# A change to a kernel

A Trainium2 kernel in raw Bass. Each change is traced through the code before it is run; then its result is given, and at the end why.

## The inputs

From the reference program:

~~~python
D_MODEL = 1024
BATCH = 1
SEQ = 512
DEPTH = 2
CHUNK = 64
Q_BLOCK = 128
ROPE_THETA = 10000.0
EPS = 1e-6
NEG_INF = -1e30
A_HEADS = 8
A_KV_HEADS = 2
A_HEAD_DIM = 64
A_WINDOW = 128
A_WIN_CHUNKS = A_WINDOW // CHUNK
MLA_HEADS = 8
MLA_Q_RANK = 256
MLA_KV_RANK = 128
MLA_NOPE = 64
MLA_ROPE = 32
MLA_V = 64
FOX_HEADS = 8
FOX_HEAD_DIM = 64
N_BRANCH = 3
BRANCH_WIDTH = 512
P_HEADS = 8
P_NKEYS = 128
P_EXPERTS = P_NKEYS * P_NKEYS
P_DKEY = 128
P_HALF = P_DKEY // 2
P_TOPK = 16
P_TOKEN_BLOCK = 128
IN_SIZES = (A_HEADS * A_HEAD_DIM, A_KV_HEADS * A_HEAD_DIM, A_KV_HEADS * A_HEAD_DIM,
            MLA_Q_RANK, MLA_KV_RANK, MLA_ROPE,
            FOX_HEADS * FOX_HEAD_DIM, FOX_HEADS * FOX_HEAD_DIM, FOX_HEADS * FOX_HEAD_DIM, FOX_HEADS,
            N_BRANCH * D_MODEL)
IN_COLS = sum(IN_SIZES)
kernel_name = "hybrid_chunk_causal_swa_mla_fox_peer"
~~~

The reference program's inputs, by name, type and shape:

~~~text
x: float32 [1, 512, 1024]
c: float32 [1, 1024]
w_ada: float32 [2, 1024, 6144]
b_ada: float32 [2, 6144]
norm1_g: float32 [2, 1024]
norm2_g: float32 [2, 1024]
w_in: float32 [2, 1024, 5800]
b_gate: float32 [2, 3072]
b_forget: float32 [2, 8]
swa_sink: float32 [2, 8]
swa_qnorm: float32 [2, 64]
swa_knorm: float32 [2, 64]
mla_q_norm: float32 [2, 256]
mla_w_q_up: float32 [2, 256, 768]
mla_kv_norm: float32 [2, 128]
mla_w_kv_up: float32 [2, 128, 1024]
mla_qnorm: float32 [2, 96]
mla_knorm: float32 [2, 96]
fox_qnorm: float32 [2, 64]
fox_knorm: float32 [2, 64]
w_branch: float32 [2, 3, 512, 1024]
w_out: float32 [2, 1024, 1024]
peer_w_q: float32 [2, 1024, 1024]
peer_sub_keys: float32 [2, 2, 128, 64]
peer_u: float32 [2, 16384, 1024]
peer_v: float32 [2, 16384, 1024]
~~~

## The kernel

This version passes the check below. Parts that the changes do not touch are left out, as marked.

~~~python
from contextlib import ExitStack
import numpy as np
import concourse.bass as bass
from concourse import mybir
F32 = mybir.dt.float32
F32R = mybir.dt.float32r
BF16 = mybir.dt.bfloat16
U32 = mybir.dt.uint32
ALU = mybir.AluOpType
ACT = mybir.ActivationFunctionType
AX = mybir.AxisListType
ds = bass.ds
LAYERS = 2
D = 1024
T = 512
KT = D // 128
TT = T // 128
HEADS = 8
PAIRS = HEADS // 2
# ... lines 20 to 24 left out
GROUP = 4
TOKENS = 32
# ... lines 27 to 29 left out
TILES = {
# ... lines 31 to 43 left out
STEPS = {"ada": 6, "norm1": 1, "swa_kv": 1, "swa": PAIRS, "mla_c": 1, "mla": PAIRS, "fox": PAIRS,
# ... lines 45 to 64 left out
class Signal:
    def __init__(self, sem, per_step, credit=1):
        self.sem = sem
        self.per_step = per_step
        self.credit = credit
        self.base, n = {}, credit
        for stage in STAGES:
            self.base[stage] = n
            n += STEPS[stage] * per_step.get(stage, 0)
        self.per_layer = n - credit
    def at(self, stage, layer, step, n):
        return layer * self.per_layer + step * self.per_step.get(stage, 0) + (self.base[stage] + n)
# ... lines 77 to 100 left out
def build_trunk(nc, x_t, stream, vecs, consts, tab_u, tab_v, out_t, route_dram, stages=None, layers=LAYERS):
    stages = stages or STAGES
    ctx = ExitStack()
    with ctx:
        def sb(name, shape, dt=F32):
            return ctx.enter_context(nc.sbuf_tensor(name, shape, dt))
        def sem(name):
            return ctx.enter_context(nc.semaphore(name))
        signals = []
        def signal(name, per_step, credit=1):
            signals.append(Signal(sem(name), per_step, credit))
            return signals[-1]
        C = sb("C", [128, CONST_COLS])
        V = sb("V", [128, VEC_COLS])
# ... lines 115 to 129 stand in the diff
            a = arena[:, at[0]:at[0] + cols]
            at[0] += cols
            if dt != F32:
                a = a.bitcast(dt)
            if len(shape) == 1:
# ... lines 135 to 138 left out
        oT = [carve(4 * T, [4, T]) for _ in range(3)]
# ... lines 140 to 149 left out
        probs = carve(2 * T, [2, T])
        pnorm = carve(2 * T, [2, T])
        probsT = carve(2 * T, [2, T])
        stat = carve(64, [64])
        fgt = carve(4 * T, [4, T])
# ... lines 155 to 160 stand in the diff
        q_peer = carve(2 * T, [2, T])
        sval_cur = carve(2 * TT * 2 * 16, [2, TT, 2, 16])
        sidx_cur = carve(2 * TT * 2 * 16, [2, TT, 2, 16], U32)
        rest = carve(8 * 128, [8, 128])
# ... lines 165 to 174 left out
        pickT = carve(3 * T, [3, T])
        keep = at[0]
        route = [carve(128 * TOKENS, [128, TOKENS]) for _ in range(2)]
        oh_i = carve(2 * 4 * 128, [2, 4, 128])
# ... lines 179 to 189 stand in the diff
        def cst(name):
            a, w = CONST[name]
            return C[:, a:a + w]
        def vec(name):
# ... lines 194 to 198 left out
        setup_done = sem("setup_done")
        vecs_loaded = sem("vecs_loaded")
        cond_sigmoid = sem("cond_sigmoid")
        cond_ready = sem("cond_ready")
# ... lines 203 to 209 stand in the diff
        mod_columns = signal("mod_columns", {"ada": 1})
        mod_drained = signal("mod_drained", {"ada": 1})
        squares = signal("squares", {"norm1": KT, "norm2": KT})
        square_sums = signal("square_sums", {"norm1": KT, "norm2": KT})
# ... lines 214 to 248 left out
        Q = 2 * TOKENS // 4
        onehots = signal("onehots", {"route": Q})
        route_product = signal("route_product", {"route": Q})
        route_copied = signal("route_copied", {"route": Q})
        route_stored = [signal(f"route_stored{b}", {"route": 16}, credit=0) for b in range(2)]
        route_free = [signal(f"route_free{b}", {"route": 1}) for b in range(2)]
        route_loaded = signal("route_loaded", {"dense": 16}, credit=0)
# ... lines 256 to 270 stand in the diff
            return [s for s in STAGES if s in stages_]
        nstage = len(stages)
        def enter(eng, stage, layer):
            eng.wait_ge(boundary, (layer * nstage + stages.index(stage)) * 4 + 1)
# ... lines 275 to 277 left out
        def tile(stage, layer, step, n):
            slots = TILES[stage][1]
            slot, turn = slots[n], slots[:n + 1].count(slots[n])
            loaded = tile_loaded[slot]
            return W[:, slot, :], loaded.sem, loaded.at(stage, layer, step, 16 * turn)
        def earlier(signal, stage, layer, step, n, depth):
            return signal.at(stage, layer, step, max(n - depth + 1, 0))
        def proj_wait(eng, stage, layer, step, n):
            if stage == "mla" and n < 4:
                eng.wait_ge(proj_ready.sem, proj_ready.at(stage, layer, step, n + 1))
            elif stage == "mla_c" and n == 3:
                eng.wait_ge(proj_ready.sem, proj_ready.at(stage, layer, step, 1))
            else:
                t = {"mla": 0, "mla_c": min(n, 3)}.get(stage, n)
                eng.wait_ge(tile_used.sem, tile_used.at(stage, layer, step, t + 1))
# ... lines 293 to 313 left out
        block = ctx.enter_context(nc.Block())
        @block.sync
        def _(sp):
            sp.dma_start(C[:], consts).then_inc(consts_loaded, 16)
            sp.dma_start(xT[:], x_t).then_inc(x_loaded, 16)
            with sp.Fori(0, layers) as layer:
                sp.dma_start(V[:], vecs[layer]).then_inc(vecs_loaded, 16)
                tenant = {}
                count = 0
                for stage in [s for s in stages if s in TILES]:
                    steps, slots = TILES[stage]
                    before = [tenant[s] for s in slots if s in tenant]
                    if before:
                        sp.wait_ge(tile_used.sem, layer * tile_used.per_layer + (max(before) + 1))
                        sp.sem_inc(held, 1)
                    with sp.Fori(0, steps) as step:
# ... lines 330 to 336 stand in the diff
                                src = tab[layer * KEYS + step * GROUP + n % GROUP]
# ... lines 338 to 344 stand in the diff
            sp.dma_start(out_t, xT[:]).then_inc(out_stored, 16)
            sp.wait_ge(out_stored, 16)
        @block.tensor
        def _(pe):
            mm = nc.tensor.matmul
            def product3(out, w, a, first, last):
                mm(out, w[0], a[0], start=first, stop=False)
                mm(out, w[0], a[1], start=False, stop=False)
                return mm(out, w[1], a[0], start=False, stop=last)
            def load_wait(stage, layer, step, n):
                w, loaded, value = tile(stage, layer, step, n)
                pe.wait_ge(loaded, value)
                return w
            def project(out, w, act, width=128, off=0, pitch=128, kts=KT):
                for k in range(kts):
                    last = mm(out, w[:, k * pitch + off:k * pitch + off + width], act[:, k, :],
                              start=(k == 0), stop=(k == kts - 1))
                return last
# ... lines 363 to 369 left out
            def proj_bank(stage, layer, step, n):
                pe.wait_ge(proj_drained.sem, earlier(proj_drained, stage, layer, step, n, 2))
                return P0[n % 2]
            def norm_sums(stage, layer, step, u):
                tiles_, parts, _, _, _, ones, rot = norms(stage)[u]
                first = sum(len(x[0]) for x in norms(stage)[:u])
                for i, n in enumerate(tiles_):
# ... lines 377 to 379 left out
                    elif i == 0:
                        pe.wait_ge(proj_rstd.sem, proj_rstd.at(stage, layer, step, u))
                    last = mm(NS[0:parts, :], ones[0:parts, 0:parts], sq[0:parts, (first + i) % 2, :],
                              start=(i == 0), stop=(i == len(tiles_) - 1))
                last.then_inc(proj_sums.sem, 1)
            def norm_rotate(stage, layer, step, u):
                tiles_, parts, _, _, _, _, rot = norms(stage)[u]
# ... lines 387 to 389 left out
            def values(stage, layer, step, n, w, act, off, pitch, kts, src=0):
                bank = proj_bank(stage, layer, step, n)
                for t in range(TT):
                    for k in range(kts):
                        last = mm(bank[:, t * 128:(t + 1) * 128], act[:, src + k, t * 128:(t + 1) * 128],
                                  w[:, k * pitch + off:k * pitch + off + 128], start=(k == 0), stop=(k == kts - 1))
                last.then_inc(tile_used.sem, 1)
            def attention(stage, layer, step):
# ... lines 398 to 400 left out
                def scores(u):
                    e, i = units[u]
                    rows, q, k = head(stage, e)
                    tiles_ = key_tiles(stage, i)
                    width = len(tiles_) * 128
                    pe.wait_ge(probs_ready.sem, earlier(probs_ready, stage, layer, step, u, 2))
                    if stage == "fox" and i == 0:
                        pe.wait_ge(forget_bias.sem, forget_bias.at(stage, layer, step, e + 1))
                    masked = width if stage == "swa" else 128
                    for lo, hi in ((0, width - masked), (width - masked, width)):
                        if lo == hi:
                            continue
                        out = S0[u % 2][:, lo:hi]
                        plain = hi < width
                        last = mm(out, q[rows, i * 128:(i + 1) * 128],
                                  k[rows, tiles_[0] * 128 + lo:tiles_[0] * 128 + hi],
                                  start=True, stop=plain and stage != "fox")
                        if stage == "fox":
                            bias_rows = slice(64 * e, 64 * e + 40)
                            last = mm(out, fq_head[bias_rows, e, i * 128:(i + 1) * 128], cst("fk")[bias_rows, lo:hi],
                                      start=False, stop=plain)
                    mlo = m0 + (256 - width if stage == "swa" else 0)
                    mm(out, ident16[:], masks16[:, mlo:mlo + masked], start=False, stop=True
                       ).then_inc(scores_ready.sem, 1)
                def turn(u):
# ... lines 426 to 428 left out
                    pe.wait_ge(turned_copied.sem, earlier(turned_copied, stage, layer, step, u, 2))
                    for b in range(n):
                        last = nc.tensor.transpose(T0[u % 2][:, b * 128:(b + 1) * 128],
                                                   pnorm[:, u % 2, b * 128:(b + 1) * 128], cst("ident"))
                    last.then_inc(probs_turned.sem, 1)
                def output(u):
# ... lines 435 to 439 left out
                    for b, kt in enumerate(tiles_):
                        last = mm(O0[64 * e:64 * e + 64, i * 128:(i + 1) * 128], v_cur[:, kt, 64 * e:64 * e + 64],
                                  probsT[:, u % 2, b * 128:(b + 1) * 128], start=(b == 0), stop=(b == len(tiles_) - 1))
                    last.then_inc(unit_out.sem, 1)
# ... lines 444 to 452 left out
            with pe.Fori(0, layers) as layer:
                if "ada" in stages:
# ... lines 455 to 457 left out
                    with pe.Fori(0, STEPS["ada"]) as step:
                        for k in range(KT):
# ... lines 460 to 462 left out
                            for h in range(2):
                                last = mm(PS[h][0:1, :], cond[:, 1, k:k + 1], w[:, h * 512:(h + 1) * 512],
# ... lines 465 to 468 left out
                        for k in range(KT):
                            last = mm(PS[2][:, k:k + 1], row[0:1, k * 128:(k + 1) * 128], cst("one")[0:1, :],
# ... lines 471 to 533 left out
                if "fox" in stages:
                    enter(pe, "fox", layer)
                    with pe.Fori(0, PAIRS) as step:
                        for n in range(2):
                            w = load_wait("fox", layer, step, n)
                            project(proj_bank("fox", layer, step, n)[:], w, hT).then_inc(tile_used.sem, 1)
# ... lines 540 to 546 left out
                if "gates" in stages:
                    enter(pe, "gates", layer)
                    with pe.Fori(0, 4) as step:
                        tile_of = [0, 1, 3, 4, 6, 7]
                        wb = {}
                        for g in range(6):
                            i = g % 3
                            w = load_wait("gates", layer, step, tile_of[g])
                            pe.wait_ge(branch_gated.sem, earlier(branch_gated, "gates", layer, step, g, 2))
                            project(PS[g % 2][:], w, hT).then_inc(tile_used.sem, 1)
                            if g % 2 == 0:
                                wb[g // 2] = load_wait("gates", layer, step, 3 * (g // 2) + 2)
                            last = project(PS[2 + g % 2][:], wb[g // 2][:, (g % 2) * 512:(g % 2) * 512 + 512], oT[i], kts=4)
                            last.then_inc((branch_ready if g % 2 == 0 else tile_used).sem, 1)
                    leave(pe)
                if "w_out" in stages:
                    enter(pe, "w_out", layer)
                    with pe.Fori(0, 2) as step:
                        for n in range(4):
                            w = load_wait("w_out", layer, step, n)
                            pe.wait_ge(mixed.sem, earlier(mixed, "w_out", layer, step, n, 4))
                            project(PS[n][:], w, mixT).then_inc(tile_used.sem, 1)
# ... lines 569 to 571 left out
                if "query" in stages:
                    enter(pe, "query", layer)
                    with pe.Fori(0, 4) as step:
                        for e in range(2):
                            w = load_wait("query", layer, step, e)
                            pe.wait_ge(query_copied.sem, earlier(query_copied, "query", layer, step, e, 2))
                            project(PS[e][:], w, hT).then_inc(tile_used.sem, 1)
                        for e in range(2):
                            pe.wait_ge(query_copied.sem, query_copied.at("query", layer, step, e + 1))
                            pe.wait_ge(key_scores_read.sem, earlier(key_scores_read, "query", layer, step, e, 2))
                            for c in range(2):
                                for t in range(TT):
                                    last = mm(PS[2 + 2 * e + c][:, t * 128:(t + 1) * 128],
                                              q_peer[64 * c:64 * c + 64, e, t * 128:(t + 1) * 128],
                                              vec("keys")[64 * c:64 * c + 64, :], start=True, stop=True)
                            last.then_inc(key_scores.sem, 1)
                    leave(pe)
                if "select" in stages:
                    enter(pe, "select", layer)
                    with pe.Fori(0, TT) as step:
                        pe.wait_ge(picks_copied.sem, picks_copied.at("select", layer, step, 0))
                        pe.wait_ge(picks_ready.sem, picks_ready.at("select", layer, step, 3))
                        for n in range(3):
                            last = nc.tensor.transpose(PS[0][:, n * 128:(n + 1) * 128], pick[:, n, :], cst("ident"))
                        last.then_inc(picks_turned.sem, 1)
                    leave(pe)
                if "route" in stages:
                    enter(pe, "route", layer)
                    with pe.Fori(0, STEPS["route"]) as step:
                        for q in range(Q):
                            pe.wait_ge(onehots.sem, onehots.at("route", layer, step, q + 1))
                            pe.wait_ge(route_copied.sem, earlier(route_copied, "route", layer, step, q, 4))
                            for t in range(4):
                                last = mm(PS[q % 4][:, t * 128:(t + 1) * 128], oh_i[:, q % 2, t, :], oh_j[:, q % 2, t, :],
                                          start=True, stop=True)
                            last.then_inc(route_product.sem, 1)
                    leave(pe)
                if "dense" in stages:
# ... lines 610 to 644 stand in the diff
                    leave(pe)
        @block.scalar
        def _(act):
            chain = Chain(act, scalar_chain)
            fn = nc.scalar.activation
            def stream_norm(stage, layer):
                enter(act, stage, layer)
                chain.begin(stage, layer, 0)
                for k in range(KT):
                    if k >= 2:
                        act.wait_ge(square_sums.sem, square_sums.at(stage, layer, 0, k - 1))
                    fn(sq[:, k % 2, :], xT[:, k, :], ACT.Square).then_inc(squares.sem, 1)
                act.wait_ge(square_sums.sem, square_sums.at(stage, layer, 0, KT))
                chain.link(fn(lnv, NS[:], ACT.Ln, bias=cst("eps"), scale=1.0 / D))
                fn(rstd[:, 0, :], lnv, ACT.Exp, scale=-0.5).then_inc(stream_rstd.sem, 1)
                b = 0 if stage == "norm1" else 3 * KT
                for k in range(KT):
                    act.wait_ge(stream_scaled.sem, stream_scaled.at(stage, layer, 0, k + 1))
                    fn(hT[:, k, :], hT[:, k, :], ACT.Identity, bias=modT[:, b + k:b + k + 1])
                chain.end()
                leave(act)
            def square(stage, layer, step, n, parts, slot):
                proj_wait(act, stage, layer, step, n)
                fn(sq[0:parts, slot % 2, :], P0[n % 2][0:parts, :], ACT.Square).then_inc(proj_squared.sem, 1)
            def norm(stage, layer, step, u):
                tiles_, parts, width, _, _, _, rot = norms(stage)[u]
# ... lines 671 to 674 left out
                chain.link(fn(lnv[0:parts, :], NS[0:parts, :], ACT.Ln, bias=cst("eps")[0:parts, :], scale=1.0 / width))
                first_of = norms(stage)[u - 2][0][-1] + 1 if u >= 2 else 0
                act.wait_ge(proj_drained.sem, proj_drained.at(stage, layer, step, first_of))
                fn(rstd[0:parts, u % 2, :], lnv[0:parts, :], ACT.Exp, scale=-0.5).then_inc(proj_rstd.sem, 1)
            def attention(stage, layer, step):
                units = [(e, i) for e in range(2) for i in range(TT)]
                def expo(u):
# ... lines 682 to 685 left out
                    if stage == "swa":
                        fn(stat[:, 16 + u:17 + u], sinks[:, e:e + 1], ACT.Exp, bias=nm)
                    fn(probs[:, u % 2, 0:width], S0[u % 2][:, 0:width], ACT.Exp, bias=nm,
                       accum_out=stat[:, 8 + u:9 + u]).then_inc(probs_ready.sem, 1)
                def copy(u):
# ... lines 691 to 693 left out
                    act.wait_ge(unit_out.sem, earlier(unit_out, stage, layer, step, u, 2))
                    fn(probsT[:, u % 2, 0:width], T0[u % 2][:, 0:width], ACT.Copy).then_inc(turned_copied.sem, 1)
# ... lines 696 to 701 left out
            fn(ident16[:], cst("ident"), ACT.Copy).then_inc(setup_done, 1)
# ... lines 703 to 705 left out
            with act.Fori(0, layers) as layer:
                if "ada" in stages:
                    enter(act, "ada", layer)
                    act.wait_ge(vecs_loaded, layer * 16 + 16)
                    fn(cond[:, 0, :], vec("c"), ACT.Sigmoid).then_inc(cond_sigmoid, 1)
                    with act.Fori(0, STEPS["ada"]) as step:
                        chain.begin("ada", layer, step)
                        for h in range(2):
                            act.wait_ge(tile_used.sem, tile_used.at("ada", layer, step, 8))
                            if h == 0:
                                act.wait_ge(mod_columns.sem, mod_columns.at("ada", layer, step, 0))
                            fn(row[0:1, h * 512:(h + 1) * 512], PS[h][0:1, :], ACT.Copy).then_inc(row_copied.sem, 1)
# ... lines 718 to 737 left out
                if "gates" in stages:
                    enter(act, "gates", layer)
                    with act.Fori(0, 4) as step:
                        act.wait_ge(bias_copied.sem, bias_copied.at("gates", layer, step, 1))
                        for g in range(6):
                            t = [0, 1, 3, 4, 6, 7][g]
                            act.wait_ge(tile_used.sem, tile_used.at("gates", layer, step, t + 1))
                            act.wait_ge(branch_gated.sem, earlier(branch_gated, "gates", layer, step, g, 2))
                            fn(sig[:, g % 2, :], PS[g % 2][:], ACT.Sigmoid, bias=gate_b[:, g:g + 1]).then_inc(gate_open.sem, 1)
# ... lines 747 to 752 left out
                if "query" in stages:
                    enter(act, "query", layer)
                    with act.Fori(0, 4) as step:
                        for e in range(2):
                            act.wait_ge(tile_used.sem, tile_used.at("query", layer, step, e + 1))
                            act.wait_ge(key_scores.sem, earlier(key_scores, "query", layer, step, e, 2))
                            fn(q_peer[:, e, :], PS[e][:], ACT.Copy).then_inc(query_copied.sem, 1)
                    leave(act)
                if "select" in stages:
                    enter(act, "select", layer)
                    with act.Fori(0, TT) as step:
                        act.wait_ge(pick_shifted.sem, pick_shifted.at("select", layer, step, 1))
                        t2 = top.rearrange("p h k -> p (h k)")
                        fn(t2, t2, ACT.Exp).then_inc(pick_exp.sem, 1)
                    leave(act)
                if "route" in stages:
                    enter(act, "route", layer)
                    with act.Fori(0, STEPS["route"]) as step:
                        for q in range(Q):
# ... lines 772 to 776 left out
                            fn(route[b][:, :, t0:t0 + 4], PS[q % 4][:].rearrange("p (t j) -> p j t", t=4), ACT.Copy
                               ).then_inc(route_copied.sem, 1)
                    leave(act)
                if "dense" in stages:
# ... lines 781 to 806 stand in the diff
                    leave(act)
# ... lines 808 to 814 stand in the diff
                if s.credit:
                    pool.sem_inc(s.sem, s.credit)
            pool.sem_inc(boundary, 1)
            with pool.Fori(0, layers) as layer:
                for stage in stages:
                    enter(pool, stage, layer)
                    if stage == "route":
                        with pool.Fori(0, STEPS["route"]) as step:
# ... lines 823 to 830 left out
                    if stage == "dense":
                        with pool.Fori(0, STEPS["dense"]) as step:
                            for j in range(GROUP):
                                pool.wait_ge(u_hi_done.sem, u_hi_done.at("dense", layer, step, j + 1))
                                raw, _, _ = tile("dense", layer, step, j)
                                nc.gpsimd.tensor_tensor(u_parts[1][:, j % 2, :], raw, u_parts[0][:, j % 2, :].bitcast(F32),
                                                        ALU.subtract).then_inc(u_lo_done.sem, 1)
# ... lines 838 to 841 left out
        def _(dve):
            chain = Chain(dve, vector_chain)
            chain.held = held
            stt, tt, ts = nc.vector.scalar_tensor_tensor, nc.vector.tensor_tensor, nc.vector.tensor_scalar
            def stream_norm(stage, layer):
# ... lines 847 to 851 left out
                chain.link(stt(g, sc, 1.0, vec("norm1" if n1 else "norm2"), ALU.add, ALU.mult))
                dve.wait_ge(stream_rstd.sem, stream_rstd.at(stage, layer, 0, 1))
                for k in range(KT):
                    stt(hT[:, k, :], xT[:, k, :], g[:, k:k + 1], rstd[:, 0, :], ALU.mult, ALU.mult
# ... lines 856 to 858 left out
            def norm(stage, layer, step, u):
                tiles_, parts, _, gains, dests, _, rot = norms(stage)[u]
# ... lines 861 to 879 left out
            def attention(stage, layer, step, o):
                units = [(e, i) for e in range(2) for i in range(TT)]
                def maxi(u):
# ... lines 883 to 886 left out
                    if stage == "swa":
                        chain.link(nc.vector.tensor_reduce(nm, S0[u % 2][:, 0:width], AX.X, ALU.max))
                        ts(nm, nm, sinks[:, e:e + 1], -1.0, ALU.max, ALU.mult).then_inc(max_ready.sem, 1)
# ... lines 890 to 892 left out
                def scale(u):
# ... lines 894 to 900 left out
                    dve.wait_ge(probs_turned.sem, earlier(probs_turned, stage, layer, step, u, 2))
# ... lines 902 to 913 left out
            with dve.Fori(0, layers) as layer:
                if "ada" in stages:
                    enter(dve, "ada", layer)
                    dve.wait_ge(cond_sigmoid, layer + 1)
                    tt(cond[:, 1, :], vec("c"), cond[:, 0, :], ALU.mult).then_inc(cond_ready, 1)
# ... lines 919 to 1005 left out
                if "query" in stages:
                    enter(dve, "query", layer)
                    with dve.Fori(0, 4) as step:
                        chain.begin("query", layer, step)
                        for e in range(2):
# ... lines 1011 to 1015 left out
                            for t, c in cells:
                                s, v, _ = cell(t, c)
# ... lines 1018 to 1043 left out
                if "select" in stages:
                    enter(dve, "select", layer)
                    with dve.Fori(0, TT) as step:
# ... lines 1047 to 1075 left out
                        for half in range(2):
                            chain.link(tt(onehot16, pos_f[:, half, :].unsqueeze(2).broadcast_to([128, 128, 16]),
                                          cst("iota")[:, 0:16].unsqueeze(1).broadcast_to([128, 128, 16]), ALU.is_equal))
                            o4 = onehot16.rearrange("p (h k) c -> p h k c", h=HEADS)
                            chain.link(tt(o4, o4, si[:, :, half, :].unsqueeze(2).broadcast_to([128, HEADS, 16, 16]),
                                          ALU.mult))
# ... lines 1082 to 1088 left out
                        tt(pick[:, 2, :].rearrange("p (h k) -> p h k", h=HEADS), top,
                           esum[:, 1, :].unsqueeze(2).broadcast_to([128, HEADS, 16]), ALU.mult).then_inc(picks_ready.sem, 1)
                        dve.wait_ge(picks_turned.sem, picks_turned.at("select", layer, step, 1))
                        nc.vector.tensor_copy(pickT[:, :, ds(step * 128, 128)],
                                              PS[0][:, 0:384].rearrange("p (n t) -> p n t", n=3)
# ... lines 1094 to 1096 left out
                if "route" in stages:
                    enter(dve, "route", layer)
                    with dve.Fori(0, STEPS["route"]) as step:
                        for q in range(Q):
                            dve.wait_ge(route_product.sem, earlier(route_product, "route", layer, step, q, 2))
                            for t in range(4):
                                tok = step * (2 * TOKENS) + (4 * q + t)
                                ts(oh_i[:, q % 2, t, :], cst("iota"), pickT[:, 0, ds(tok, 1)], None, ALU.is_equal)
                                last = ts(oh_j[:, q % 2, t, :], cst("iota"), pickT[:, 1, ds(tok, 1)],
                                          pickT[:, 2, ds(tok, 1)], ALU.is_equal, ALU.mult)
                            last.then_inc(onehots.sem, 1)
                    leave(dve)
                if "dense" in stages:
                    enter(dve, "dense", layer)
                    for k in range(KT):
                        dve.wait_ge(h_hi_done, layer * KT + (k + 1))
                        tt(h_parts[1][:, k, :], hT[:, k, :], h_parts[0][:, k, :].bitcast(F32), ALU.subtract
                           ).then_inc(h_lo_done, 1)
# ... lines 1115 to 1143 stand in the diff
                    for k in range(KT):
                        stt(xT[:, k, :], mixT[:, k, :], modT[:, 5 * KT + k:5 * KT + k + 1], xT[:, k, :], ALU.mult, ALU.add)
                    leave(dve)
    assert not MISCOUNTED, MISCOUNTED
def lay_constants():
# ... lines 1149 to 1289 left out
~~~

## The check

Each version is built for the chip and then run in the instruction-level simulator with its race detector on. The run must end, and the outputs must be finite and agree with the reference within bounds. A version can fail by a data race, a semaphore race, a deadlock, NaN or inf, wrong values, a read of memory that it has not written, or a refusal by the build. The simulator fills memory that was never written with NaN and refuses most reads of bytes that still belong to an earlier tile.

## Change 1, to the kernel above

~~~diff
--- before.py
+++ after.py
@@ -115,15 +115,14 @@
         ident16 = sb("ident16", [128, 128], BF16)
         masks16 = sb("masks16", [128, 512], BF16)
         xT = sb("xT", [128, KT, T])
-        hT = sb("hT", [128, KT, T])
         mixT = sb("mixT", [128, KT, T])
         W = sb("W", [128, SLOTS, 1024])
         cond = sb("cond", [128, 2, KT])
-        row = sb("row", [1, 1024])
         modT = sb("modT", [128, 6 * KT])
         gain = sb("gain", [128, 2 * KT])
         gq = sb("gq", [128, 3])
         mixer_memory = ExitStack()
+        hT = mixer_memory.enter_context(nc.sbuf_tensor("hT", [128, KT, T], F32))
         arena = mixer_memory.enter_context(nc.sbuf_tensor("arena", [128, 22 * 1024], F32))
         at = [0]
         def carve(cols, shape, dt=F32):
@@ -155,6 +154,7 @@
         fq_head = carve(2 * T, [2, T])
         sig, gated = probs, pnorm
         gate_b = carve(8, [8])
+        row = fgt.rearrange("p a n -> p (a n)")[0:1, 0:1024]
         sinks = carve(2, [2])
         assert at[0] <= 22 * 1024, at[0]
         at[0] = 0
@@ -179,11 +179,12 @@
         oh_j = carve(2 * 4 * 128, [2, 4, 128])
         assert at[0] <= 22 * 1024
         mixer_memory.close()
-        h_parts = [sb("h_hi", [128, KT, T], F32R), sb("h_lo", [128, KT, T], F32R)]
+        h_lo = sb("h_lo", [128, KT, T], F32R)
+        h_parts = [sb("h_hi", [128, KT, T], F32R), h_lo]
         u_parts = [sb("u_hi", [128, 2, 1024], F32R), sb("u_lo", [128, 2, 1024], F32R)]
         v_parts = [sb("v_hi", [128, GROUP, 1024], F32R), sb("v_lo", [128, GROUP, 1024], F32R)]
         a_parts = [sb("a_hi", [128, GROUP, T], F32R), sb("a_lo", [128, GROUP, T], F32R)]
-        act_out = sb("act_out", [128, 2, T])
+        act_out = sb("act_out", [128, GROUP, T])
         g_cur = sb("g_cur", [128, T // TOKENS, GROUP * TOKENS])
         PS = [ctx.enter_context(nc.psum_tensor(f"bank{i}", [128, 512], F32)) for i in range(8)]
         P0, S0, T0, O0, NS = PS[0:2], PS[2:4], PS[4:6], PS[6], PS[7]
@@ -203,7 +204,7 @@
         sum_cleared = sem("sum_cleared")
         tile_loaded = [signal(f"tile_loaded{s}", {n: 16 * k.count(s) for n, (_, k) in TILES.items()}, credit=0)
                        for s in range(SLOTS)]
-        tile_used = signal("tile_used", {n: len(k) for n, (_, k) in TILES.items()}, credit=8)
+        tile_used = signal("tile_used", {n: len(k) for n, (_, k) in TILES.items() if n != "dense"}, credit=8)
         boundary = sem("boundary")
         held = sem("held")
         row_copied = signal("row_copied", {"ada": 2})
@@ -256,15 +257,17 @@
         h_hi_done = sem("h_hi_done")
         h_lo_done = sem("h_lo_done")
         u_hi_done = signal("u_hi_done", {"dense": GROUP})
-        u_lo_done = signal("u_lo_done", {"dense": GROUP})
+        u_lo_done = signal("u_lo_done", {"dense": GROUP}, credit=GROUP)
         v_hi_done = signal("v_hi_done", {"dense": GROUP})
-        v_lo_done = signal("v_lo_done", {"dense": GROUP})
-        activation_product = signal("activation_product", {"dense": GROUP})
+        v_lo_done = signal("v_lo_done", {"dense": GROUP}, credit=GROUP)
+        u_used = signal("u_used", {"dense": GROUP}, credit=GROUP)
+        v_used = signal("v_used", {"dense": GROUP}, credit=GROUP)
+        gelu_done = signal("gelu_done", {"dense": GROUP}, credit=GROUP)
+        weighted = signal("weighted", {"dense": GROUP})
         a_hi_done = signal("a_hi_done", {"dense": GROUP})
-        gelu_done = signal("gelu_done", {"dense": GROUP})
-        weighted = signal("weighted", {"dense": GROUP})
+        a_lo_done = signal("a_lo_done", {"dense": GROUP}, credit=GROUP)
         y_ready = signal("y_ready", {"dense": KT - 1})
-        y_added = signal("y_added", {"dense": KT})
+        y_added = signal("y_added", {"dense": KT}, credit=GROUP)
         vector_chain = signal("vector_chain", VECTOR_LINKS)
         scalar_chain = signal("scalar_chain", SCALAR_LINKS)
         def used(stages_):
@@ -330,7 +333,11 @@
                         for n, slot in enumerate(slots):
                             same = [i - len(slots) for i in range(len(slots)) if slots[i] == slot] + \
                                    [i for i in range(n) if slots[i] == slot]
-                            if steps > 1 or same[-1] >= 0:
+                            if stage == "dense" and n < GROUP:
+                                sp.wait_ge(u_lo_done.sem, u_lo_done.at("dense", layer, step, n - 1))
+                            elif stage == "dense":
+                                sp.wait_ge(v_lo_done.sem, v_lo_done.at("dense", layer, step, n + 1 - 2 * GROUP))
+                            elif steps > 1 or same[-1] >= 0:
                                 sp.wait_ge(tile_used.sem, tile_used.at(stage, layer, step, same[-1] + 1))
                             if stage == "dense":
                                 tab = tab_u if n < GROUP else tab_v
@@ -338,7 +345,8 @@
                             else:
                                 src = stream[layer * STREAM_TILES + step * len(slots) + (count + n)]
                             sp.dma_start(W[:, slot, :], src).then_inc(tile_loaded[slot].sem, 16)
-                            tenant[slot] = tile_used.base[stage] + (steps - 1) * len(slots) + n
+                            if stage != "dense":
+                                tenant[slot] = tile_used.base[stage] + (steps - 1) * len(slots) + n
                     count += steps * len(slots)
                 sp.wait_ge(boundary, (layer + 1) * (nstage * 4) + 1)
                 sp.sem_inc(held, 1)
@@ -610,35 +618,34 @@
                     enter(pe, "dense", layer)
                     pe.wait_ge(h_lo_done, (layer + 1) * KT)
                     pe.sem_inc(held, 1)
-                    with pe.Fori(0, STEPS["dense"]) as step:
+                    def scores(step, ahead=0):
                         for j in range(GROUP):
-                            pe.wait_ge(u_lo_done.sem, u_lo_done.at("dense", layer, step, j + 1))
-                            pe.wait_ge(gelu_done.sem, earlier(gelu_done, "dense", layer, step, j, 4))
+                            n = ahead * GROUP + j + 1
+                            pe.wait_ge(u_lo_done.sem, u_lo_done.at("dense", layer, step, n))
+                            pe.wait_ge(gelu_done.sem, gelu_done.at("dense", layer, step, n - GROUP))
                             for k in range(KT):
                                 last = product3(PS[j][:], [u[:, j % 2, k * 128:(k + 1) * 128] for u in u_parts],
                                                 [h[:, k, :] for h in h_parts], k == 0, k == KT - 1)
-                            last.then_inc(tile_used.sem, 1)
-                        def apply(m, j):
-                            if m == 0:
-                                pe.wait_ge(v_lo_done.sem, v_lo_done.at("dense", layer, step, j + 1))
-                                pe.wait_ge(weighted.sem, weighted.at("dense", layer, step, j + 1))
-                            if j == 0:
-                                pe.wait_ge(y_added.sem, earlier(y_added, "dense", layer, step, m, 4))
-                            last = product3(PS[4 + m % 4][:], [v[:, j, m * 128:(m + 1) * 128] for v in v_parts],
-                                            [a[:, j, :] for a in a_parts], j == 0, j == GROUP - 1)
-                            if m == KT - 1:
-                                last.then_inc(tile_used.sem, 1)
-                            elif j == GROUP - 1:
-                                last.then_inc(y_ready.sem, 1)
-                        for j in range(GROUP - 1):
-                            apply(0, j)
-                        for j in range(GROUP - 1):
-                            apply(1, j)
-                        apply(0, GROUP - 1)
-                        apply(1, GROUP - 1)
-                        for m in range(2, KT):
+                            last.then_inc(u_used.sem, 1)
+                    def outputs(step):
+                        for m in range(KT):
                             for j in range(GROUP):
-                                apply(m, j)
+                                if m == 0:
+                                    pe.wait_ge(v_lo_done.sem, v_lo_done.at("dense", layer, step, j + 1))
+                                    pe.wait_ge(a_lo_done.sem, a_lo_done.at("dense", layer, step, j + 1))
+                                if j == 0:
+                                    pe.wait_ge(y_added.sem, y_added.at("dense", layer, step, m - 3))
+                                last = product3(PS[4 + m % 4][:], [v[:, j, m * 128:(m + 1) * 128] for v in v_parts],
+                                                [a[:, j, :] for a in a_parts], j == 0, j == GROUP - 1)
+                                if m == KT - 1:
+                                    last.then_inc(v_used.sem, 1)
+                                elif j == GROUP - 1:
+                                    last.then_inc(y_ready.sem, 1)
+                    scores(0)
+                    with pe.Fori(0, STEPS["dense"] - 1) as step:
+                        scores(step, ahead=1)
+                        outputs(step)
+                    outputs(STEPS["dense"] - 1)
                     leave(pe)
                 if "final" in stages:
                     enter(pe, "final", layer)
@@ -781,26 +788,45 @@
                     enter(act, "dense", layer)
                     for k in range(KT):
                         fn(h_parts[0][:, k, :], hT[:, k, :], ACT.Copy).then_inc(h_hi_done, 1)
-                    with act.Fori(0, STEPS["dense"]) as step:
-                        def lead(n):
-                            raw, loaded, value = tile("dense", layer, step, n)
-                            act.wait_ge(loaded, value)
-                            j = n % GROUP
-                            if n < GROUP:
-                                act.wait_ge(tile_used.sem, tile_used.at("dense", layer, step, j - 1) if j >= 2
-                                            else tile_used.at("dense", layer, step, j - GROUP - 1))
-                                fn(u_parts[0][:, j % 2, :], raw, ACT.Copy).then_inc(u_hi_done.sem, 1)
-                            else:
-                                fn(v_parts[0][:, j, :], raw, ACT.Copy).then_inc(v_hi_done.sem, 1)
-                        lead(0)
-                        lead(1)
+                    def lead_u(step, j, ahead=0):
+                        raw, loaded, _ = tile("dense", layer, step, j)
+                        act.wait_ge(loaded, tile_loaded[TILES["dense"][1][j]].at(
+                            "dense", layer, step, 32 * ahead + 16 * (j // 2 + 1)))
+                        act.wait_ge(u_used.sem, u_used.at("dense", layer, step, ahead * GROUP + j - 1))
+                        fn(u_parts[0][:, j % 2, :], raw, ACT.Copy).then_inc(u_hi_done.sem, 1)
+                    def lead_v(step, j):
+                        raw, loaded, value = tile("dense", layer, step, GROUP + j)
+                        act.wait_ge(loaded, value)
+                        act.wait_ge(v_used.sem, v_used.at("dense", layer, step, j + 1 - GROUP))
+                        fn(v_parts[0][:, j, :], raw, ACT.Copy).then_inc(v_hi_done.sem, 1)
+                    def gelu(step, j, ahead=0):
+                        n = ahead * GROUP + j + 1
+                        act.wait_ge(u_used.sem, u_used.at("dense", layer, step, n))
+                        act.wait_ge(a_lo_done.sem, a_lo_done.at("dense", layer, step, n - GROUP))
+                        fn(act_out[:, j, :], PS[j][:], ACT.Gelu).then_inc(gelu_done.sem, 1)
+                    def lead_next(step, j, ahead=0):
+                        if j < GROUP - 2:
+                            lead_u(step, j + 2, ahead)
+                        else:
+                            lead_u(step, j + 2 - GROUP, ahead + 1)
+                    lead_u(0, 0)
+                    lead_u(0, 1)
+                    for j in range(GROUP):
+                        gelu(0, j)
+                        lead_next(0, j)
+                    with act.Fori(0, STEPS["dense"] - 2) as step:
                         for j in range(GROUP):
-                            act.wait_ge(tile_used.sem, tile_used.at("dense", layer, step, j + 1))
-                            act.wait_ge(weighted.sem, earlier(weighted, "dense", layer, step, j, 2))
-                            fn(act_out[:, j % 2, :], PS[j][:], ACT.Gelu).then_inc(gelu_done.sem, 1)
-                            if j + 2 < GROUP:
-                                lead(j + 2)
-                            lead(GROUP + j)
+                            lead_v(step, j)
+                            gelu(step, j, ahead=1)
+                            lead_next(step, j, ahead=1)
+                    step = STEPS["dense"] - 2
+                    for j in range(GROUP):
+                        lead_v(step, j)
+                        gelu(step, j, ahead=1)
+                        if j < GROUP - 2:
+                            lead_next(step, j, ahead=1)
+                    for j in range(GROUP):
+                        lead_v(step + 1, j)
                     leave(act)
                 if "final" in stages:
                     enter(act, "final", layer)
@@ -808,7 +834,7 @@
         @block.gpsimd
         def _(pool):
             def load_routes(layer, step):
-                pool.wait_ge(activation_product.sem, activation_product.at("dense", layer, step, 0))
+                pool.wait_ge(weighted.sem, weighted.at("dense", layer, step, 0))
                 pool.dma_start(g_cur[:], route_dram[:, :, ds(step * (GROUP * TOKENS), GROUP * TOKENS)]
                                ).then_inc(route_loaded.sem, 16)
             for s in signals:
@@ -1115,29 +1141,41 @@
                     nc.vector.memset(mixT[:], 0.0).then_inc(sum_cleared, 1)
                     dve.wait_ge(sum_cleared, layer + 1)
                     dve.sem_inc(held, 1)
-                    with dve.Fori(0, STEPS["dense"]) as step:
-                        for j in range(GROUP):
-                            if j == 0:
-                                dve.wait_ge(route_loaded.sem, route_loaded.at("dense", layer, step, 16))
-                            dve.wait_ge(gelu_done.sem, gelu_done.at("dense", layer, step, j + 1))
-                            a3 = act_out[:, j % 2, :].rearrange("p (g t) -> p g t", t=TOKENS)
-                            tt(a3, a3, g_cur[:, :, j * TOKENS:(j + 1) * TOKENS], ALU.mult
-                               ).then_inc(activation_product.sem, 1)
-                            dve.wait_ge(activation_product.sem, activation_product.at("dense", layer, step, j + 1))
-                            nc.vector.tensor_copy(a_parts[0][:, j, :], act_out[:, j % 2, :]).then_inc(a_hi_done.sem, 1)
-                            dve.wait_ge(a_hi_done.sem, a_hi_done.at("dense", layer, step, j + 1))
-                            tt(a_parts[1][:, j, :], act_out[:, j % 2, :], a_parts[0][:, j, :].bitcast(F32),
-                               ALU.subtract).then_inc(weighted.sem, 1)
-                            dve.wait_ge(v_hi_done.sem, v_hi_done.at("dense", layer, step, j + 1))
-                            raw, _, _ = tile("dense", layer, step, GROUP + j)
-                            tt(v_parts[1][:, j, :], raw, v_parts[0][:, j, :].bitcast(F32), ALU.subtract
-                               ).then_inc(v_lo_done.sem, 1)
+                    def weigh(step, j, ahead=0):
+                        n = ahead * GROUP + j + 1
+                        if j == 0:
+                            dve.wait_ge(route_loaded.sem, route_loaded.at("dense", layer, step, 16 * (ahead + 1)))
+                        dve.wait_ge(gelu_done.sem, gelu_done.at("dense", layer, step, n))
+                        a3 = act_out[:, j, :].rearrange("p (g t) -> p g t", t=TOKENS)
+                        tt(a3, a3, g_cur[:, :, j * TOKENS:(j + 1) * TOKENS], ALU.mult).then_inc(weighted.sem, 1)
+                    def split(step, j):
+                        dve.wait_ge(weighted.sem, weighted.at("dense", layer, step, j + 1))
+                        dve.wait_ge(v_used.sem, v_used.at("dense", layer, step, j + 1 - GROUP))
+                        nc.vector.tensor_copy(a_parts[0][:, j, :], act_out[:, j, :]).then_inc(a_hi_done.sem, 1)
+                        dve.wait_ge(a_hi_done.sem, a_hi_done.at("dense", layer, step, j + 1))
+                        tt(a_parts[1][:, j, :], act_out[:, j, :], a_parts[0][:, j, :].bitcast(F32),
+                           ALU.subtract).then_inc(a_lo_done.sem, 1)
+                        dve.wait_ge(v_hi_done.sem, v_hi_done.at("dense", layer, step, j + 1))
+                        raw, _, _ = tile("dense", layer, step, GROUP + j)
+                        tt(v_parts[1][:, j, :], raw, v_parts[0][:, j, :].bitcast(F32), ALU.subtract
+                           ).then_inc(v_lo_done.sem, 1)
+                    def add_up(step):
                         for m in range(KT):
                             if m < KT - 1:
                                 dve.wait_ge(y_ready.sem, y_ready.at("dense", layer, step, m + 1))
                             else:
-                                dve.wait_ge(tile_used.sem, tile_used.at("dense", layer, step, 2 * GROUP))
+                                dve.wait_ge(v_used.sem, v_used.at("dense", layer, step, GROUP))
                             tt(mixT[:, m, :], mixT[:, m, :], PS[4 + m % 4][:], ALU.add).then_inc(y_added.sem, 1)
+                    for j in range(GROUP):
+                        weigh(0, j)
+                    with dve.Fori(0, STEPS["dense"] - 1) as step:
+                        for j in range(GROUP):
+                            split(step, j)
+                            weigh(step, j, ahead=1)
+                        add_up(step)
+                    for j in range(GROUP):
+                        split(STEPS["dense"] - 1, j)
+                    add_up(STEPS["dense"] - 1)
                     leave(dve)
                 if "final" in stages:
                     enter(dve, "final", layer)
~~~

### Trace

1. The diff, hunk by hunk:
 - Allocation: `hT` moves into `mixer_memory`. `row` becomes a view of `fgt`. `h_lo` is allocated first after `mixer_memory.close()`. `act_out` grows from 2 to GROUP slices.
 - Signals: `tile_used` loses its dense count. `u_used`, `v_used` and `a_lo_done` are new, `activation_product` goes, and several credits become GROUP = 4.
 - Sync: dense tiles wait on `u_lo_done` (n < 4) or `v_lo_done` (n >= 4), and dense no longer enters `tenant`.
 - Tensor: `scores` runs one step ahead of `outputs`.
 - Scalar: `lead_u`, `lead_v`, `gelu` and `lead_next`, with a peeled prologue and epilogue.
 - Pool: `load_routes` waits on `weighted`.
 - Vector: `weigh`, `split`, `add_up`, pipelined by one step.

2. Space. Before, the dense phase held `hT` 16 KiB, `row` 4, h 32, u 16, v 32, a 16, `act_out` 4 and `g_cur` 8 per partition, 128 KiB above the rest. After, it holds h 32, u 16, v 32, a 16, `act_out` 8 and `g_cur` 8, 112 KiB. The mixer phase holds 88 + 16 KiB. Space shrinks.

3. Does `h_lo` over `hT` corrupt it? Both are [128, KT, T] with 4-byte elements, and each is the first allocation after `gq`, so they coincide if freed space is reused from the start. `fn(h_parts[0][:, k, :], hT[:, k, :], ACT.Copy)` reads slice k and increments `h_hi_done`; Vector waits `layer * KT + (k + 1)` and then writes slice k from slice k, element on element. Both reads of a slice precede its overwrite.

4. `row` lies on partition 0 of `fgt`. Its Scalar copies in `ada` precede the Tensor reads `row[0:1, k * 128:(k + 1) * 128]`, and `enter` separates `ada` from the later arena users. The wait between those copies and reads is in omitted lines, which the diff does not touch.

5. Credits. `Signal.at` adds the credit through `base`, and Pool issues `sem_inc(s.sem, s.credit)` before the first boundary increment. Among the lowest first-step targets are `v_used` j+1-4 = -3, value 1; `y_added` m-3 = -3, value 1; `gelu_done` and `a_lo_done` n-4 = -3, value 1; `u_used` -1, value 3. A count of c real events therefore needs value 4+c, ignoring the layer offset.

6. Sync order. The loop is `for n, slot in enumerate(slots)`, and n < 4 selects `tab_u`, so each step issues u0 u1 u2 u3 v0 v1 v2 v3. Real counts demanded:
 - step 0: u2 needs 1 u_lo, u3 needs 2; the v loads need none.
 - step 1: u0..u3 need 3, 4, 5, 6 u_lo; v0..v3 need `at(1, n+1-8)`, that is 1, 2, 3, 4 v_lo.
 - step 2: u0 needs 7 u_lo, but it stands behind v3 of step 1 on the same instruction stream.
 So u0 of step 2 is not issued until all four v_lo of step 0 exist.

7. Scalar order, prologue: lead_u(0,0), lead_u(0,1), gelu(0,0), lead_u(0,2), gelu(0,1), lead_u(0,3), gelu(0,2), lead_u(1,0), gelu(0,3), lead_u(1,1). These need only loads through u1 of step 1, which wait on 4 u_lo. Pool supplies those as the leads go, and Tensor's `scores(0)` supplies `u_used`. No block here.

8. Scalar loop, step 0:
 - j=0: lead_v(0,0), gelu for step 1 j=0, lead_u for step 1 j=2. Load u2 of step 1 needs 5 u_lo, available after lead_u(1,0).
 - j=1: lead_v(0,1), gelu(1,1), lead_u(1,3).
 - j=2: lead_v(0,2), gelu(1,2), then `lead_next(step, 2, ahead=1)`. Since 2 is not below GROUP - 2, this calls `lead_u(step, 0, 2)`, u0 of step 2.
 - j=3: only now lead_v(0,3).

9. Can u0 of step 2 be loaded at that point? `lead_u` waits for 32*2 + 16*1 = 80 on slot `TILES["dense"][1][0]`. The slot table is omitted, but the formula and the depth-2 sync wait fit a slot filled by u0 and u2 each step: 16, 32 | 48, 64 | 80. The value 80 is the u0 load of step 2.
 By step 6 that load follows v3 of step 1, whose wait is `v_lo_done.at("dense", layer, 1, 0)`, value 8, four real increments.

10. Who makes the fourth? Vector's `split(0, 3)`, which waits `v_hi_done.at("dense", layer, 0, 4)`. The fourth v_hi comes from lead_v(0,3), issued by Scalar at j=3, behind the blocked lead_u(2,0). The ring is Scalar lead_u(2,0) -> Sync v3 of step 1 -> Vector split(0,3) -> Scalar lead_v(0,3). The Trainium skill's PSUM page states that the ScalarE queue is strict FIFO, so lead_v(0,3) cannot overtake.

11. Could something earlier supply these counts? `v_lo_done` is incremented only in `split`, once per j, and its credit is already in the target. `tile_loaded` has credit 0 and is incremented only by Sync's DMAs. Could Vector stop before split(0,3)? weigh(1,2) needs gelu(1,2), which precedes the blocked lead, and `route_loaded` 32 follows Pool's wait on four `weighted`. Vector reaches split(0,3), does its a_lo and stops at v_hi 4.

12. The rest, briefly. `gelu` waits for `a_lo_done` of the previous step before rewriting `act_out[:, j]`. `a_parts` and `v_parts` are guarded by `v_used`. PSUM banks 0-3 are guarded by `gelu_done` and 4-7 by `y_added` m-3. `load_routes` waits for all four `weighted` of the step before. No race appears on the way to the stop.

13. Weighing. The ring needs no unlucky timing: it closes in dense step 0 of layer 0 on every schedule. The one unseen support is the slot table, which the new wait values pin down closely. The forecast is a hang, with Scalar waiting for a tile that Sync holds behind a v load waiting on Scalar's own later copy.

Verdict before the run: it deadlocks (chance of passing: 4 in 100).

### Result

The version deadlocked.

~~~text
DeadlockException: Deadlock detected!
simulate(): machine quiescent with 7 timeline(s) still parked — deadlock:
  Core 0: ACT waits for SP, SP waits for DVE, DVE waits for ACT.
  The program has branches, so an instruction said to be still to come may never run.
  Core 0: ACT is stuck at I-3703 (EventSemaphore, just before kernel.py:796): tile_loaded4 (Sem112) is 384 and must be >= 400. SP I-118 (DMACopy, kernel.py:347) adds 16 on each pass of its loop, and SP is stuck in that loop at I-541; 6 more instructions would add to it.
  Core 0: SP is stuck at I-541 (DMACopy, kernel.py:347): v_lo_done (Sem167) is 7 and must be >= 8. DVE I-6933 (TensorTensor, kernel.py:1160) adds 1 on each pass of its loop, and DVE is stuck in that loop at I-6979; 7 more instructions would add to it.
  Core 0: DVE is stuck at I-6979 (TensorTensor, kernel.py:1160): v_hi_done (Sem166) is 4 and must be >= 5. ACT I-3646 (Activation, kernel.py:801) adds 1 on each pass of its loop, and ACT is stuck in that loop at I-3703; 11 more instructions would add to it.
  Core 0: PL is stuck at I-4061 (TensorTensor, kernel.py:862): u_hi_done (Sem164) is 9 and must be >= 10. ACT I-3571 (Activation, kernel.py:796) adds 1 on each pass of its loop, and ACT is stuck in that loop at I-3703; 11 more instructions would add to it.
  Core 0: PE is stuck at I-2367 (EventSemaphore, just before kernel.py:359): v_lo_done (Sem167) is 7 and must be >= 8. DVE I-6933 (TensorTensor, kernel.py:1160) adds 1 on each pass of its loop, and DVE is stuck in that loop at I-6979; 7 more instructions would add to it.
~~~

## Trying a fix

Steps 8 to 10 found it. `tile_loaded4` short of 400 is `lead_u` for u0 of step 2; `v_lo_done` 7, not 8, is Sync's v3 wait; `v_hi_done` 4, not 5, is `split(0, 3)`. The repair must issue `lead_v(step, 3)` before that `lead_u`; reordering Scalar alone suffices.

~~~diff
--- before.py
+++ after.py
@@ -819,4 +819,7 @@
                             lead_v(step, j)
                             gelu(step, j, ahead=1)
+                            if j < GROUP - 2:
+                                lead_next(step, j, ahead=1)
+                        for j in range(GROUP - 2, GROUP):
                             lead_next(step, j, ahead=1)
                     step = STEPS["dense"] - 2
~~~

All four `lead_v` and `gelu` calls now precede the leads of step + 2, so `split(step, 3)` can finish and Sync can pass v3. `gelu` at j=3 needs only u3 of step + 1, led at j=1. Event counts and buffer guards stay unchanged. The risks are a fault past the old stop: the left-out placement of `load_routes`, the `h_lo` overlay, or a use of `row` in later layers. None is visible in the printed code. Chance of passing: 85 in 100.

The patched version passed the check.

The run confirms that the reordered leads free the ring and that no hidden fault fails the check; it was not run on a chip. The patch cures the fault but orders more than needed: u0 of step + 2 now also follows `gelu` at j=3. By the printed waits, moving only `lead_v(step, 3)` ahead would do. The try's "must issue" is too strong: by those waits, Sync could instead load u0 of step + 2 before v3 of step + 1, which would also open this ring (not run). "needs only u3" is false: `gelu` also waits for `a_lo_done`, which `split(step, 3)` supplies. The forecast on `load_routes` rested on left-out lines.

## Why change 1 failed

An engine that works in order must not wait for a later tile while it still owes a copy that the load queue needs to reach that tile. The rule comes from the code's waits and from the Trainium skill's PSUM page on the ScalarE queue. Before the change, each trip of Scalar's dense loop led only tiles of its own step, so no copy of one step stood behind a load of a later one. The skill's page on debugging hangs lists unsatisfiable semaphore waits as a cause, so a chip should hang too (not run).

The trace in hindsight. The forecast of the first run was right. Steps 6 and 8 to 10 decided it, and they hold: the load order, the blocking `lead_u` at j=2, the value 8, and the ring of Scalar, Sync and Vector.

Step 9 rested on the left-out slot table; the 16 missing on `tile_loaded4` fits its reading. Step 11's stop of Vector at the fourth v_hi is settled by `v_hi_done` 4 of 5.

Step 3 rested on how freed space is reused, and step 4 on left-out `ada` lines. The patched version keeps both hunks and passed, which agrees with them without testing either alone.

To carry over. When a software pipeline makes an in-order engine copy a tile of a later step, list the loads that the issuing queue places before that tile, and check that no copy still behind the blocking wait is needed to release them.
